# A change to a kernel

A Trainium2 kernel in raw Bass. Each change is traced through the code before it is run; then its result is given, and at the end why.

## The inputs

From the reference program:

~~~python
D_MODEL = 1024
BATCH = 1
SEQ = 128
DEPTH = 2
DEC_BATCH = 1
DEC_SEQ = 512
PAST_LEN = 128
GRID_W = 64
POOL_WINDOWS = (2, 4, 8, 16)
POOL_GROUPS = 4
POOL_GC = 128
POOL_WIDTH = POOL_GROUPS * POOL_GC
NA_HEADS = 8
NA_HEAD_DIM = 64
NA_WIDTH = NA_HEADS * NA_HEAD_DIM
NA_WIN_ROWS = 8
NA_WIN_COLS = 16
MLA_HEADS = 8
MLA_NOPE_DIM = 64
MLA_ROPE_DIM = 32
MLA_V_DIM = 64
MLA_QK_DIM = MLA_NOPE_DIM + MLA_ROPE_DIM
MLA_Q_LORA = 384
MLA_KV_LORA = 256
MLA_WIDTH = MLA_HEADS * MLA_V_DIM
N_BRANCHES = 3
BRANCH_WIDTH = 512
IN_SPLIT_SIZES = (POOL_WIDTH, NA_WIDTH, NA_WIDTH, NA_WIDTH, MLA_Q_LORA, MLA_KV_LORA, MLA_ROPE_DIM, N_BRANCHES * D_MODEL)
IN_COLS = POOL_WIDTH + 3 * NA_WIDTH + MLA_Q_LORA + MLA_KV_LORA + MLA_ROPE_DIM + N_BRANCHES * D_MODEL
N_GROUPS = 4
EXPERTS_PER_GROUP = 4
N_EXPERTS = N_GROUPS * EXPERTS_PER_GROUP
TOP_K = 2
EXPERT_FF = 256
ROPE_BASE = 10000.0
EPS = 1e-6
Q_BLOCK = 128
NEG_INF = -1e30
kernel_name = 'hybrid_diffusion_prefix_step'
~~~

The reference program's inputs, by name, type and shape:

~~~text
x_prompt: float32 [1, 128, 1024]
x_sample: float32 [1, 512, 1024]
cache_na_k: float32 [1, 2, 128, 8, 64]
cache_na_v: float32 [1, 2, 128, 8, 64]
cache_mla_ckv: float32 [1, 2, 128, 256]
cache_mla_kpe: float32 [1, 2, 128, 32]
c: float32 [1, 1024]
c_ctx: float32 [1024]
w_mod: float32 [2, 1024, 6144]
b_mod: float32 [2, 6144]
g_pre_mix: float32 [2, 1024]
g_post_mix: float32 [2, 1024]
g_pre_ffn: float32 [2, 1024]
g_post_ffn: float32 [2, 1024]
w_in: float32 [2, 1024, 5792]
w_pool: float32 [2, 4, 128, 128]
pool_scale: float32 [2, 512]
na_rpb: float32 [2, 8, 15, 31]
mla_q_norm: float32 [2, 384]
mla_w_uq: float32 [2, 384, 768]
mla_kv_norm: float32 [2, 256]
mla_w_ukv: float32 [2, 256, 1024]
w_branch: float32 [2, 3, 512, 1024]
w_out: float32 [2, 1024, 1024]
w_group_router: float32 [2, 1024, 4]
w_expert_router: float32 [2, 1024, 16]
w_exp_gate: float32 [2, 16, 1024, 256]
w_exp_up: float32 [2, 16, 1024, 256]
w_exp_down: float32 [2, 16, 256, 1024]
~~~

## The kernel

This version passes the check below. Parts that the changes do not touch are left out, as marked.

~~~python
import concourse.bass as bass
from concourse import mybir
from contextlib import ExitStack
F32 = mybir.dt.float32
F32R = mybir.dt.float32r
U32 = mybir.dt.uint32
ALU = mybir.AluOpType
ACT = mybir.ActivationFunctionType
AX_X = mybir.AxisListType.X
ds = bass.ds
P = 128
D = 1024
KD = D // P
N_CTX, N_LAT = 128, 512
T = N_CTX + N_LAT
TT = T // P
N_CACHE = 128
KEYS = T + N_CACHE
KT = KEYS // P
DEPTH = 2
# ... lines 21 to 23 left out
NH, HD = 8, 64
NM = NH * HD // P
RD = 32
QKD = HD + RD
QL, KVL = 384, 256
QT, KVT = QL // P, KVL // P
LOW = QL + KVL + RD
MOD = 6 * D
NMOD = MOD // 512
# ... lines 33 to 41 left out
BLOCK = P
NB = (2 * T + NE * (BLOCK - 1)) // BLOCK
NB += NB % 2
NEG = -1e30
LEAST = -3e38
U_AT, NQ_AT, NK_AT, NV_AT, LOW_AT, G_AT = 0, 512, 1024, 1536, 2048, 2048 + LOW
NPAIR = 3
NSLOT = 3
# ... lines 50 to 62 stand in the diff
def mod_before(n):
    return n - 1 if n < N_IN else n - 2 if n >= N_IN + 2 else None
def plan_jobs():
    jobs = [("xt", t) for t in range(TT)]
    jobs += [("nk", m) for m in range(NM)] + [("nv", a, t) for a in range(2) for t in range(TT)]
    jobs += [("nq", m) for m in range(NM)] + [("u", m) for m in range(NM)]
    for t in range(TT):
        jobs.append(("low", t))
# ... lines 71 to 88 stand in the diff
    return jobs + TAIL
HALVES = [(("nk",), a, ("nk", 2 * a + 1)) for a in range(2)] + [(("nv",), a, ("nv", a, TT - 1)) for a in range(2)]
HALVES += [((kind,), a, (kind, 2 * a + 1)) for kind in ("nq", "u") for a in range(2)]
N_WIN = len(HALVES)
HALVES += [(("gate", c, n), a, ("gate", 4 * c + 2 * a + 1, n)) for c in range(2) for n in range(3) for a in range(2)]
HALF_OF = {(key, a): i for i, (key, a, _) in enumerate(HALVES)}
def plan_chunks():
    def mods(a, b):
# ... lines 97 to 103 stand in the diff
    chunks += [(("out", 0), ("y", TT - 1)), (("out", 1), ("y", TT - 1))] + mods(N_IN, NMOD)
    return chunks
def bass_hybrid_step(nc, x0, k_cache_t, v_cache, ckv_cache_t, kpe_cache_t, c_t, mod_aux, w_mod, w_in, w_pool,
                     pool_scale, rpb_rows, q_norm, kv_norm, w_uq, w_ukv, w_branch, w_out, w_router,
                     w_gate, w_up, w_down, consts, zeros,
                     x_res, o_nk_t, o_nv, o_ckv_t, o_kpe):
    jobs, chunks = plan_jobs(), plan_chunks()
    PAIR_OF = {key: i % NPAIR for i, key in enumerate(jobs)}
    USE_OF = {key: i // NPAIR + 1 for i, key in enumerate(jobs)}
    SLOT_OF = {key: i % NSLOT for i, (key, _) in enumerate(chunks)}
    FILL_OF = {key: i // NSLOT + 1 for i, (key, _) in enumerate(chunks)}
    with ExitStack() as ctx:
        sems = []
        def sem(name):
            s = ctx.enter_context(nc.semaphore(name))
            sems.append(s)
            return s
        def sb(name, shape, dt=F32):
            return ctx.enter_context(nc.sbuf_tensor(name, shape, dt))
# ... lines 123 to 129 left out
        NQ_W, T_W, NK_W, NV_W = NM * T, NH * DR * GW, NM * KEYS, KT * 512
        R1_W = NQ_W + T_W + NK_W + NV_W
        r1, r1_r = twins("r1", R1_W)
        PART = KD * 256
        mid, mid_r = twins("mid", 4 * PART)
        LOW_W = QT * T + KVT * KEYS
# ... lines 136 to 143 left out
        def view(buf, at, n, **kw):
            v = buf[:, at:at + n]
            if kw:
                (name, size), = kw.items()
                v = v.rearrange(f"p ({name} z) -> p {name} z", **{name: size})
            return v
        low_t = view(mid, 0, LOW_W)
        kpeT = view(mid, LOW_W, KEYS)
        low_tm = view(mid, LOW_W + KEYS, 2 * LOW)
        pp = view(mid, LOW_W + KEYS + 2 * LOW, 4 * T)
# ... lines 154 to 162 left out
        nqT = view(r1, 0, NQ_W, m=NM)
        tb = view(r1, NQ_W, T_W, h=NH)
        nkT = view(r1, NQ_W + T_W, NK_W, m=NM)
        nv = view(r1, NQ_W + T_W + NK_W, NV_W, t=KT)
        qT = view(r1, 0, NH * T, h=NH)
        kT = view(r1, NH * T, NH * KEYS, h=NH)
        vm = view(r1, NH * T + NH * KEYS, KT * 512, t=KT)
        assert NH * T + NH * KEYS + KT * 512 <= R1_W
        cqT = view(low_t, 0, QT * T, k=QT)
        ckvT = view(low_t, QT * T, KVT * KEYS, k=KVT)
# ... lines 173 to 178 stand in the diff
        sum_b = view(ysT, NM * T + PADT, PADT)
        mergedT = view(hT, 0, KD * T, k=KD)
        yT[0] = view(r1, 2 * KD * T, NM * T, m=NM)
        sig = view(r1, (2 * KD + NM) * T, 2 * T, a=2)
        prod = view(r1, (2 * KD + NM + 2) * T, 2 * T, a=2)
        x2 = view(r1, KD * T, TT * D, t=TT)
        gb1 = view(u_sb, 0, 2 * D, a=2)
        bc2 = view(r1, 0, 4 * D, a=4)
        yb = view(pp, 0, 2 * D, a=2)
        h2 = view(ysT, 0, TT * D, t=TT)
# ... lines 189 to 199 stand in the diff
        pro_aux = view(r1, SLOT, 4 * 1024, a=4)
        pro_st = view(r1, 2 * SLOT, 4 * 512, a=4)
        xg = view(r1, 0, 2 * D, a=2)
        xgT = view(r1, 2 * D, 2 * D, a=2)
        yo = view(r1, 10 * D, 2 * D, a=2)
        sil = view(r1, 12 * D, 2 * FF, a=2)
        hid = view(r1, 12 * D + 2 * FF, 2 * FF, a=2)
        gb2 = view(u_sb, 0, 2 * D, a=2)
        picks = [view(ysT, 2 * t * D, 2 * D, a=2) if t < 2 else view(r1, (0, 2, 10)[t - 2] * D, 2 * D, a=2) for t in range(TT)]
        assert 10 * D >= 2 * KD * T and 12 * D + 4 * FF <= R1_W
        at = 0
# ... lines 211 to 217 left out
        ident, tri, ones = const("ident"), const("tri"), const("ones")
# ... lines 219 to 221 left out
        sm_at = [0]
        def sm(n):
            a = sm_at[0]
            sm_at[0] += n
            assert sm_at[0] <= 1000
            return small[:, a:a + n]
        ss, rs, rstd = sm(8), sm(8), sm(8)
# ... lines 229 to 234 stand in the diff
        LG = NG + NE
        lg = sm(TT * LG).rearrange("p (t n) -> p t n", t=TT)
        def smt(n):
            return sm(TT * n).rearrange("p (t n) -> p t n", t=TT)
        gmax, gsum, gate1, gate2, m1, m2 = smt(1), smt(1), smt(1), smt(1), smt(1), smt(1)
        e4, oh_g, el, oh1, oh2, w4 = smt(4), smt(4), smt(4), smt(4), smt(4), smt(4)
        ch1, ch2, chs = smt(NE), smt(NE), smt(NE)
# ... lines 242 to 255 left out
        pair = [ctx.enter_context(nc.psum_tensor(f"pair{i}", [P, 1024], F32)) for i in range(NPAIR)]
        opair = ctx.enter_context(nc.psum_tensor("opair", [P, 1024], F32))
        MID = 512 - T // 2
# ... lines 259 to 265 left out
        consts_in, x_copied, ids_zeroed, list_zeroed, rows_zeroed, cv_in, cv_ready = (
            ctx.enter_context(nc.semaphore(n)) for n in ("consts_in", "x_copied", "ids_zeroed", "list_zeroed", "rows_zeroed", "cv_in", "cv_ready"))
        pro_in = [ctx.enter_context(nc.semaphore(f"pro_in{i}")) for i in range(4)]
        pro_aux_in, pro_filled, pro_step, pro_rows, pro_stored = (
            ctx.enter_context(nc.semaphore(n)) for n in ("pro_aux_in", "pro_filled", "pro_step", "pro_rows", "pro_stored"))
        layer_done = ctx.enter_context(nc.semaphore("layer_done"))
        go = {e: ctx.enter_context(nc.semaphore("go_" + e)) for e in ("pe", "act", "dve", "pool")}
        filled = [sem(f"filled{i}") for i in range(NPAIR)]
        freed = [sem(f"freed{i}") for i in range(NPAIR)]
        landed = [sem(f"landed{i}") for i in range(NSLOT)]
        aux_in = [sem(f"aux_in{i}") for i in range(2)]
        mod_row, bc_in, x_in = sem("mod_row"), sem("bc_in"), [sem(f"x_in{i}") for i in range(TT)]
        mod_stored = [sem(f"mod_stored{i}") for i in range(2)]
        bias_in, bias_masked, caches_in, small_in, kpe_in = (sem(n) for n in ("bias_in", "bias_masked", "caches_in", "small_in", "kpe_in"))
        pooled, pool_step, kpe_copied = (sem(n) for n in ("pooled", "pool_step", "kpe_copied"))
        dve_step, act_step = sem("dve_step"), sem("act_step")
        ms_ready, root_ready = sem("ms_ready"), sem("root_ready")
        sq_ready, h_ready = sem("sq_ready"), sem("h_ready")
        high_ready, parts_ready, h_high_ready, h_parts_ready, g_high_ready, g_parts_ready = (
            sem(n) for n in ("high_ready", "parts_ready", "h_high_ready", "h_parts_ready", "g_high_ready", "g_parts_ready"))
# ... lines 286 to 291 stand in the diff
        routed_a, routed_b, chosen, slots_ready, list_in, blocks_ready = (
            sem(n) for n in ("routed_a", "routed_b", "chosen", "slots_ready", "list_in", "blocks_ready"))
        scattered, id_ready, ran_on = sem("scattered"), sem("id_ready"), sem("ran_on")
        xg_in = [sem(f"xg_in{i}") for i in range(2)]
        picked = [sem(f"picked{i}") for i in range(TT)]
        up_in = [sem(f"up_in{i}") for i in range(2)]
        down_in = [sem(f"down_in{i}") for i in range(2)]
        t_filled, t_freed, h_filled, sil_ready, hid_ready, y_filled, y_read = (
            sem(n) for n in ("t_filled", "t_freed", "h_filled", "sil_ready", "hid_ready", "y_filled", "y_read"))
        yo_stored = [sem(f"yo_stored{i}") for i in range(2)]
        mixed, x_stored, sq3, ms3, root3 = (sem(n) for n in ("mixed", "x_stored", "sq3", "ms3", "root3"))
        def pair_for(eng, key):
            if USE_OF[key] > 1:
                eng.wait_ge(freed[PAIR_OF[key]], USE_OF[key] - 1)
            return pair[PAIR_OF[key]]
        def await_job(eng, key):
            eng.wait_ge(filled[PAIR_OF[key]], USE_OF[key])
            return pair[PAIR_OF[key]]
        def await_read(eng, key):
            eng.wait_ge(freed[PAIR_OF[key]], USE_OF[key])
# ... lines 312 to 315 left out
        def await_mod_stored(eng, n):
            eng.wait_ge(mod_stored[n % 2], 16 * (n // 2 + 1))
        block = ctx.enter_context(nc.Block())
        @block.sync
        def _(sp):
# ... lines 321 to 328 left out
            with sp.Fori(0, DEPTH) as L:
# ... lines 330 to 355 left out
                def store_mods(upto):
                    while stored[0] <= upto:
# ... lines 358 to 360 left out
                        sp.dma_start(mod_rows[:, j * 512:(j + 1) * 512], modst[n][0:2]).then_inc(mod_stored[n % 2], 16)
# ... lines 362 to 368 left out
                for i, (key, _) in enumerate(chunks):
                    if i >= NSLOT:
# ... lines 371 to 373 left out
                        else:
                            await_job(sp, last_reader)
                        if before[0] == "mod":
                            store_mods(before[1])
                    if key[0] == "mod":
                        n = key[1]
                        j, ahead = MODS[n]
                        if mod_before(n) is not None:
# ... lines 382 to 388 stand in the diff
                            await_mod_stored(sp, n - 1)
                            await_job(sp, ("gate", KD - 1, 2))
                        sp.dma_start(aux[n][0:2], mod_aux[ds((L + ahead) % DEPTH, 1)][:, j:j + 1].rearrange("a b r n -> (a b r) n"))\
                            .then_inc(aux_in[n % 2], 16)
                    s = src(key)
                    k, n = s.shape[1], s.shape[2]
                    dst = view(ring, SLOT_OF[key] * SLOT, k * n, k=k)
# ... lines 396 to 403 left out
                n_pairs = sp.value_load(pair_count[0:1], min_val=1, max_val=NB // 2)
                await_job(sp, ("mod", NMOD - 2))
                with sp.Fori(0, n_pairs) as it:
                    for s in range(2):
                        if s:
                            await_job(sp, ("mod", NMOD - 1))
# ... lines 410 to 427 left out
        def _(act):
# ... lines 429 to 431 left out
            with act.Fori(0, DEPTH) as L:
# ... lines 433 to 485 left out
                act.dma_start(ckvT[:, :, T:KEYS], layer(ckv_cache_t).rearrange("a (k p) t -> p (a k) t", p=P)).then_inc(caches_in, 16)
                act.dma_start(kpeT[HD:QKD, T:KEYS], layer(kpe_cache_t).rearrange("a p t -> p (a t)")).then_inc(caches_in, 16)
# ... lines 488 to 491 left out
                for t in range(TT):
                    ps = await_job(act, ("low", t))
                    nc.scalar.activation(pp[:, 0:QL], ps[:, LMID:LMID + QL], ACT.Square,
                                         accum_out=ss2[:, 2 * t:2 * t + 1])
                    nc.scalar.activation(pp[:, QL:QL + KVL], ps[:, LMID + QL:LMID + QL + KVL], ACT.Square,
                                         accum_out=ss2[:, 2 * t + 1:2 * t + 2]).then_inc(low_sq, 1)
                    if t >= 2:
                        await_job(act, ("lowt", t - 2))
                        if t == 2:
                            act.wait_ge(kpe_out, 16)
                    nc.scalar.copy(ltm[:, t % 2, :], ps[:, LMID:LMID + LOW]).then_inc(freed[PAIR_OF[("low", t)]], 1)
                    if t == 0:
                        await_read(act, ("low", 0))
                        act.dma_start(layer(o_kpe).rearrange("a p n -> p (a n)"), ltm[:, 0, QL + KVL:LOW]).then_inc(kpe_out, 16)
                    act.wait_ge(low_ms, t + 1)
                    nc.scalar.activation(rs2[:, 2 * t:2 * t + 2], rs2[:, 2 * t:2 * t + 2], ACT.Sqrt).then_inc(low_root, 1)
                await_read(act, ("lowt", 0))
# ... lines 509 to 536 stand in the diff
                for t in range(KT):
                    ps = await_job(act, ("vm", t))
                    nc.scalar.copy(vm[:, t, :], ps[:, 0:512]).then_inc(freed[PAIR_OF[("vm", t)]], 1)
                for h in range(NH):
                    ps = await_job(act, ("kn", h))
                    nc.scalar.copy(kT[0:HD, h, :], ps[0:HD, KMID:KMID + KEYS]).then_inc(freed[PAIR_OF[("kn", h)]], 1)
# ... lines 543 to 554 stand in the diff
                    ps = await_job(act, ("gate", m, n))
                    if i >= 2:
                        await_read(act, ("branch", *MERGE[i - 2]))
                    nc.scalar.activation(sig[:, i % 2, :], ps[:, MID:MID + T], ACT.Sigmoid)\
                        .then_inc(freed[PAIR_OF[("gate", m, n)]], 1)
                    if i % 2 and N_WIN + 2 + i // 2 < len(HALVES):
# ... lines 561 to 566 stand in the diff
                def tail_transposed(t):
                    ps = await_job(act, ("ht", t))
                    if t >= 2:
                        await_job(act, ("lg", t - 2))
                    nc.scalar.copy(h2T[:, t % 2, :], ps[:, :]).then_inc(freed[PAIR_OF[("ht", t)]], 1)
                def root(t, count):
                    act.wait_ge(ms3, count)
                    nc.scalar.activation(rs[:, t:t + 1], rs[:, t:t + 1], ACT.Sqrt).then_inc(root3, 1)
                for t in range(TT):
                    ps = await_job(act, ("y", t))
                    if t >= 2:
                        act.wait_ge(x2_new, t - 1)
                    nc.scalar.activation(yb[:, t % 2, :], ps[:, :], ACT.Square, accum_out=ss[:, t:t + 1]).then_inc(sq3, 1)
# ... lines 580 to 583 left out
                    nc.scalar.activation(squares, x2[:, t, :], ACT.Square,
                                         accum_out=ss[:, t:t + 1]).then_inc(sq3, 1)
# ... lines 586 to 604 left out
                n_pairs = act.value_load(pair_count[0:1], min_val=1, max_val=NB // 2)
# ... lines 606 to 614 left out
                for t in range(TT):
                    act.wait_ge(mixed, t + 1)
                    nc.scalar.activation(hT[:, (t % 2) * D:(t % 2 + 1) * D], picks[t][:, 0, :], ACT.Square,
                                         accum_out=ss[:, t:t + 1]).then_inc(sq3, 1)
# ... lines 619 to 627 left out
        def _(dve):
# ... lines 629 to 639 left out
            with dve.Fori(0, DEPTH) as L:
                steps = [0]
                def link(ins):
                    ins.then_inc(dve_step, 1)
                    steps[0] += 1
                    dve.wait_ge(dve_step, steps[0])
                def mod_rows_of(n):
                    ps = await_job(dve, ("mod", n))
                    dve.wait_ge(aux_in[n % 2], 16 * (n // 2 + 1))
                    if mod_before(n) is not None:
                        await_mod_stored(dve, mod_before(n))
                    one = 1.0 if MODS[n][0] // 2 in (1, 4) else 0.0
                    V.scalar_tensor_tensor(out=modst[n][0:2], in0=ps[0:2, 0:512], scalar=one, in1=aux[n][0:2, 0:512],
                                           op0=ALU.add, op1=ALU.add).then_inc(freed[PAIR_OF[("mod", n)]], 1)
                    await_read(dve, ("mod", n))
                    V.tensor_tensor(modst[n][0:2], modst[n][0:2], aux[n][0:2, 512:1024], ALU.mult).then_inc(mod_row, 1)
# ... lines 656 to 678 left out
                        V.tensor_copy(nv[:, t, a * 256:(a + 1) * 256], ps[:, 0:256]).then_inc(freed[PAIR_OF[("nv", a, t)]], 1)
# ... lines 680 to 699 left out
                for t in range(TT):
                    dve.wait_ge(low_sq, t + 1)
                    V.tensor_scalar(rs2[:, 2 * t:2 * t + 1], ss2[:, 2 * t:2 * t + 1], 1.0 / QL, EPS, ALU.mult, ALU.add)
                    V.tensor_scalar(rs2[:, 2 * t + 1:2 * t + 2], ss2[:, 2 * t + 1:2 * t + 2], 1.0 / KVL, EPS,
                                    ALU.mult, ALU.add).then_inc(low_ms, 1)
                    dve.wait_ge(low_root, t + 1)
                    link(V.reciprocal(rstd2[:, 2 * t:2 * t + 2], rs2[:, 2 * t:2 * t + 2]))
                    await_read(dve, ("low", t))
                    tm = ltm[:, t % 2, :]
                    V.tensor_scalar(tm[:, 0:QL], tm[:, 0:QL], rstd2[:, 2 * t:2 * t + 1], None, ALU.mult)
                    last = V.tensor_scalar(tm[:, QL:QL + KVL], tm[:, QL:QL + KVL], rstd2[:, 2 * t + 1:2 * t + 2],
                                           None, ALU.mult)
                    if t:
# ... lines 713 to 715 left out
                        r4 = rot.rearrange("p (a j f) -> p a j f", a=2, j=2)
                        V.tensor_tensor(r4[:, :, 0, :], k4[:, :, 1, :], s4[:, :, 0, :], ALU.mult)
                        link(V.tensor_tensor(r4[:, :, 1, :], k4[:, :, 0, :], s4[:, :, 1, :], ALU.mult))
                        link(V.tensor_tensor(kp, kp, const("cos")[:, (t - 1) * RD:t * RD], ALU.mult))
                        last = V.tensor_tensor(kp, kp, rot, ALU.add)
                    last.then_inc(low_scaled, 1)
                    if t:
# ... lines 723 to 733 stand in the diff
                            V.tensor_tensor_reduce(probs[i % 3][:, 0:N_LAT], ps[:, MID:MID + N_LAT],
                                                   tb[:, h, r0 * GW:r0 * GW + N_LAT], 1.0, LEAST,
                                                   ALU.add, ALU.max, mxs[i % 2][:, 0:1])
                            V.tensor_scalar(probs[i % 3][:, N_LAT:T], ps[:, MID + N_LAT:MID + T], 1.0, LEAST,
                                            ALU.mult, ALU.max, accum_out=mxs[i % 2][:, 1:2])\
                                .then_inc(freed[PAIR_OF[(kind + "s", i)]], 1)
                            await_read(dve, (kind + "s", i))
# ... lines 741 to 778 stand in the diff
                    V.tensor_copy(qT[0:QKD, h, 0:N_CTX], ps[0:QKD, MID:MID + N_CTX])
                    V.tensor_copy(qT[0:HD, h, N_CTX:T], ps[0:HD, lat])
                    V.tensor_tensor(qT[HD:QKD, h, N_CTX:T], ps[HD:QKD, lat], const("rope")[HD:QKD], ALU.mult)
                    V.tensor_tensor(swapped[HD:QKD], ps[QKD:P, lat], const("rope")[QKD:P], ALU.mult)\
                        .then_inc(freed[PAIR_OF[("qm", h)]], 1)
                    await_read(dve, ("qm", h))
# ... lines 785 to 791 stand in the diff
                for i, (m, n) in enumerate(MERGE):
                    ps = await_job(dve, ("branch", m, n))
                    await_read(dve, ("gate", m, n))
                    out = mergedT[:, m, :] if n == 0 else prod[:, i % 2, :]
                    V.tensor_tensor(out, ps[:, MID:MID + T], sig[:, i % 2, :], ALU.mult)\
                        .then_inc(freed[PAIR_OF[("branch", m, n)]], 1)
                    if n:
                        await_read(dve, ("branch", m, n))
# ... lines 800 to 804 left out
                def inverse_root(t, count):
                    dve.wait_ge(sq3, count)
                    V.tensor_scalar(rs[:, t:t + 1], ss[:, t:t + 1], 1.0 / D, EPS, ALU.mult, ALU.add).then_inc(ms3, 1)
                    dve.wait_ge(root3, count)
                    link(V.reciprocal(rstd[:, t:t + 1], rs[:, t:t + 1]))
                def logits(t):
                    ps = await_job(dve, ("lg", t))
                    V.tensor_copy(lg[:, t, :], ps[:, 0:LG]).then_inc(freed[PAIR_OF[("lg", t)]], 1)
# ... lines 813 to 885 left out
                for t in range(TT):
                    last = V.scalar_tensor_tensor(out=slots[:, t, :], in0=blk_start, scalar=float(BLOCK),
# ... lines 888 to 915 left out
                n_pairs = dve.value_load(pair_count[0:1], min_val=2, max_val=NB // 2)
# ... lines 917 to 946 left out
        def _(pool):
# ... lines 948 to 959 left out
            with pool.Fori(0, DEPTH) as L:
                steps = [0]
                def link(ins):
                    ins.then_inc(pool_step, 1)
                    steps[0] += 1
                    pool.wait_ge(pool_step, steps[0])
# ... lines 966 to 1010 left out
                n_pairs = pool.value_load(pair_count[0:1], min_val=1, max_val=NB // 2)
# ... lines 1012 to 1036 left out
        def _(pe):
            pe.wait_ge(cv_ready, 1)
            pe.wait_ge(consts_in, 16)
            for i in range(4):
                pe.wait_ge(pro_in[i], 16)
                for k in range(KD):
                    last = nc.tensor.matmul(pair[i // 2][0:2, (i % 2) * 512:(i % 2 + 1) * 512], cvec[:, k, :],
# ... lines 1044 to 1046 left out
            with pe.Fori(0, DEPTH) as L:
# ... lines 1048 to 1050 left out
                def mm(out, lhsT, rhs, first, last):
                    return nc.tensor.matmul(out, lhsT, rhs, start=first, stop=last, skip_group_check=True)
                def channels(key, w, c0, kt, rhs, width, at_, rows=P):
                    ps = pair_for(pe, key)
                    half = width // 2
                    for j in range(2):
                        for k in range(kt):
                            last = mm(ps[0:rows, at_ + j * half:at_ + (j + 1) * half], w[:, k, c0:c0 + rows],
# ... lines 1059 to 1068 left out
                def channels_split(key, i, c0, pieces):
                    pe.wait_ge(parts_ready, i + 1)
                    ps = pair_for(pe, key)
                    for a, n, parts_at in pieces:
                        for k in range(KD):
                            w = [x[i % 2][:, k, c0:c0 + P] for x in (w_high, w_low)]
                            last = three_products(ps[:, a:a + n], w, parts_at(k), k == 0, k == KD - 1)
                    last.then_inc(filled[PAIR_OF[key]], 1)
                def tokens(key, parts, kt, lhs, t):
                    ps = pair_for(pe, key)
                    for w, a, n in parts:
                        for k in range(kt):
                            last = mm(ps[:, a:a + n], lhs[:, k, t * P:(t + 1) * P], w[:, k, :], k == 0, k == kt - 1)
                    last.then_inc(filled[PAIR_OF[key]], 1)
                def turned(key, pieces):
                    ps = pair_for(pe, key)
                    for s, a in pieces:
                        last = nc.tensor.transpose(ps[0:s.shape[1], a:a + P], s, ident)
                    last.then_inc(filled[PAIR_OF[key]], 1)
                def modulate(n):
                    w = chunk(("mod", n), KD, 512)
                    ps = pair_for(pe, ("mod", n))
                    for k in range(KD):
                        last = mm(ps[0:2, 0:512], cvec[:, k, :], w[:, k, :], k == 0, k == KD - 1)
                    last.then_inc(filled[PAIR_OF[("mod", n)]], 1)
# ... lines 1094 to 1099 left out
                for a in range(2):
                    pe.wait_ge(parts_ready, 3 + a)
                    for t in range(TT):
                        ps = pair_for(pe, ("nv", a, t))
                        for k in range(KD):
                            last = three_products(ps[:, 0:256], [x[:, t, k * P:(k + 1) * P] for x in (h_high, h_low)],
                                                  [x[a][:, k, :] for x in (w_high, w_low)], k == 0, k == KD - 1)
                        last.then_inc(filled[PAIR_OF[("nv", a, t)]], 1)
# ... lines 1108 to 1111 left out
                await_read(pe, ("xt", TT - 1))
                wa, wb = chunk(("low", 0), KD, LOW // 2), chunk(("low", 1), KD, LOW // 2)
                def low_transposes(t):
                    pe.wait_ge(low_scaled, t + 1)
                    tm = ltm[:, t % 2, :]
                    pieces = [(tm[:, k * P:(k + 1) * P], k * P) for k in range(QT + KVT)]
                    pieces.append((tm[:, QL + KVL - HD:LOW], QL + KVL))
                    turned(("lowt", t), pieces)
                for t in range(TT):
                    tokens(("low", t), [(wa, LMID, LOW // 2), (wb, 512, LOW // 2)], KD, h_t, t)
                    if t:
# ... lines 1123 to 1176 stand in the diff
                    tokens(("vm", t), [(w[:, :, 512:1024], 0, 512)], KVT, ckvT, t)
                for h in range(NH):
                    channels(("kn", h), w, h * HD, KVT, ckvT, KEYS, KMID, rows=HD)
                w = chunk(("uq",), QT, 1024)
                for h in range(NH):
                    channels(("qm", h), w, h * P, QT, cqT, T, MID)
# ... lines 1183 to 1189 stand in the diff
                    ps = pair_for(pe, ("pool", g))
                    wg = wpool_sb[:, g * P:(g + 1) * P]
                    mm(ps[:, 1024 - T:512], wg, u_pad[:, g, C_AT:C_AT + N_CTX], True, True)
                    mm(ps[:, 512:1024], wg, u_pad[:, g, L_AT:L_AT + N_LAT], True, True)\
                        .then_inc(filled[PAIR_OF[("pool", g)]], 1)
                for m, n in MERGE:
                    if m % 4 == 0:
# ... lines 1197 to 1200 left out
                    if n == 0 and m == 0:
                        await_read(pe, ("pool", NM - 1))
                    if n == 2 and m == 0:
                        pe.wait_ge(o_freed, 2 * NM)
# ... lines 1205 to 1212 left out
                def tail_logits(t):
                    await_read(pe, ("ht", t))
                    ps = pair_for(pe, ("lg", t))
                    for k in range(KD):
                        last = mm(ps[:, 0:LG], h2T[:, t % 2, k * P:(k + 1) * P], router_sb[:, k * LG:(k + 1) * LG],
# ... lines 1218 to 1236 left out
                n_pairs = pe.value_load(pair_count[0:1], min_val=2, max_val=NB // 2)
                def gathered(b, s, rnd):
                    pe.wait_ge(xg_in[s], rnd * 16 + 16)
                    pe.wait_ge(t_freed, b + 1)
                    for k in range(KD):
                        last = nc.tensor.transpose(pair[0][:, k * P:(k + 1) * P], xg[:, s, k * P:(k + 1) * P], ident)
                    last.then_inc(t_filled, 1)
                def up(b, s, rnd):
# ... lines 1245 to 1247 left out
                    for j in range(2 * FT):
                        w = w13[s][:, (j // FT) * 2048:(j // FT + 1) * 2048].rearrange("p (k f) -> p k f", k=KD)
                        for k in range(KD):
                            last = mm(pair[1][:, s * 512 + j * P:s * 512 + (j + 1) * P],
# ... lines 1252 to 1254 left out
                def down(b, s, rnd):
# ... lines 1256 to 1259 left out
                    for j in range(2):
                        for k in range(FT):
                            last = mm(out[:, j * 512:(j + 1) * 512], hid[:, s, k * P:(k + 1) * P],
# ... lines 1263 to 1282 left out
def kernel(**inputs):
# ... lines 1284 to 1298 left out
    aux = np.stack([a["b_mod"].reshape(DEPTH, NMOD, 512), gains.reshape(DEPTH, NMOD, 512)], 2).reshape(DEPTH, NMOD, 1, 1024)
# ... lines 1300 to 1308 left out
    uq = a["mla_w_uq"].reshape(DEPTH, QL, NH, QKD)
    rope = uq[..., HD:].reshape(DEPTH, QL, NH, 2, 2, RD // 4)
    ar["w_uq"] = np.concatenate([uq, rope[..., ::-1, :].reshape(DEPTH, QL, NH, RD)], -1).reshape(DEPTH, QL, NH * P)
    ukv = a["mla_w_ukv"].reshape(DEPTH, KVL, NH, 2, HD)
# ... lines 1313 to 1323 left out
    inv = 10000.0 ** (-np.arange(nf, dtype=f) / nf)
# ... lines 1325 to 1360 left out
~~~

## The check

Each version is built for the chip and then run in the instruction-level simulator with its race detector on. The run must end, and the outputs must be finite and agree with the reference within bounds. A version can fail by a data race, a semaphore race, a deadlock, NaN or inf, wrong values, a read of memory that it has not written, or a refusal by the build. The simulator fills memory that was never written with NaN and refuses most reads of bytes that still belong to an earlier tile.

## Change 1, to the kernel above

~~~diff
--- before.py
+++ after.py
@@ -50,13 +50,12 @@
 SLOT = 4096
 LAG_PT, LAG_PV = 2, 3
 def attention_steps():
-    return [(h, t) for h in range(NH) for t in range(TT)]
+    return [(h, t) for h in range(NH) for t in range(1, TT)]
 MERGE = [(m, n) for c in range(2) for n in range(3) for m in range(4 * c, 4 * c + 4)]
 CONST_COLS = [("ident", P), ("tri", P), ("ones", P), ("mask", GW), ("rope", N_LAT), ("cos", 4 * RD), ("sin", 4 * RD),
               ("rev", TT * EG), ("tok", TT), ("blk", NB), ("edge", 4 * 16)]
 MODS = [(j, 0) for j in range(4, NMOD)] + [(j, 1) for j in range(4)]
-N_IN = 6
-MOD_AT = {("na", 1, 0): 0, ("na", 3, 0): 1, ("na", 5, 0): 2, ("na", 7, 0): 3, ("ml", 1, 0): 4, ("ml", 3, 0): 5}
+N_NA, N_ML, N_IN = 2, 4, 6
 TAIL = [("y", 0), ("y", 1), ("ht", 0), ("y", 2), ("lg", 0), ("ht", 1), ("y", 3), ("lg", 1), ("ht", 2), ("y", 4),
         ("lg", 2), ("ht", 3), ("mod", 6), ("lg", 3), ("ht", 4), ("mod", 7), ("lg", 4), ("mod", 8), ("mod", 9),
         ("cnt", 0), ("mod", 10), ("mod", 11)]
@@ -71,18 +70,18 @@
         if t:
             jobs.append(("lowt", t - 1))
     jobs.append(("lowt", TT - 1))
-    def attention(kind):
+    def attention(kind, n_mod):
+        jobs.extend([(kind + "c", 0), ("mod", n_mod), (kind + "c", 1), (kind + "s", 0), ("mod", n_mod + 1), (kind + "c", 2)])
         units = attention_steps()
         for i in range(len(units) + LAG_PV):
-            if i < len(units):
+            if 0 < i < len(units):
                 jobs.append((kind + "s", i))
-                if (kind, *units[i]) in MOD_AT:
-                    jobs.append(("mod", MOD_AT[(kind, *units[i])]))
             if 0 <= i - LAG_PT < len(units):
                 jobs.append((kind + "t", i - LAG_PT))
-    attention("na")
+    attention("na", 0)
     jobs += [("vm", t) for t in range(KT)] + [("kn", h) for h in range(NH)] + [("qm", h) for h in range(NH)]
-    attention("ml")
+    attention("ml", N_NA)
+    jobs += [("mod", n) for n in range(N_ML, N_IN)]
     jobs += [("pool", g) for g in range(NM)]
     for m, n in MERGE:
         jobs += [("gate", m, n), ("branch", m, n)]
@@ -97,7 +96,7 @@
         return [(("mod", n), ("mod", n)) for n in range(a, b)]
     chunks = [((kind,), None) for kind in ("nk", "nv", "nq", "u")]
     chunks += [(("low", 0), ("low", TT - 1)), (("low", 1), ("low", TT - 1))]
-    chunks += mods(0, 4) + [(("ukv",), ("kn", NH - 1)), (("uq",), ("qm", NH - 1))] + mods(4, N_IN)
+    chunks += mods(0, N_NA) + [(("ukv",), ("kn", NH - 1)), (("uq",), ("qm", NH - 1))] + mods(N_NA, N_IN)
     for c in range(2):
         for n in range(3):
             chunks += [(("gate", c, n), None), (("branch", c, n), ("branch", 4 * c + 3, n))]
@@ -173,6 +172,7 @@
         ltm = view(low_tm, 0, 2 * LOW, a=2)
         probs = [view(pp, 0, T), view(pp, T, T), view(low_tm, 0, T)]
         probT = [view(pp, 2 * T, T), view(pp, 3 * T, T)]
+        c_probs, c_probT = view(pp, 0, NH * P, h=NH), view(pp, 2 * T, NH * P, h=NH)
         yT = [None, view(ysT, 0, NM * T, m=NM), view(ysT, NM * T, NM * T, m=NM)]
         u_pad = view(u_sb, 0, NM * PADT, m=NM)
         sum_a = view(ysT, NM * T, PADT)
@@ -189,11 +189,12 @@
         h2T = view(low_t, 0, 2 * D, a=2)
         squares = view(r1, 4 * D, D)
         tail = (2 * KD + NM + 4) * T
-        assert NH * T + NH * KEYS + KT * 512 + 1024 <= R1_W and tail + 512 <= R1_W
+        st_ml = view(r1, NH * T + NH * KEYS + KT * 512, 512)
+        assert NH * T + NH * KEYS + KT * 512 + 512 + 1024 <= R1_W and tail + 512 <= R1_W
         aux_na, aux_ml = view(ysT, NM * T + 2 * PADT, 1024), view(r1, R1_W - 1024, 1024)
         st_in = view(low_tm, T, 512)
-        aux = [aux_na] * 4 + [aux_ml] * 2 + [view(low_tm, 0, 1024), view(low_t, 2 * D, 1024)] * 3
-        modst = [st_in] * N_IN + [view(r1, tail, 512), view(pp, 2 * D, 512)] * 3
+        aux = [aux_na] * N_NA + [aux_ml] * (N_IN - N_NA) + [view(low_tm, 0, 1024), view(low_t, 2 * D, 1024)] * 3
+        modst = [st_in] * N_NA + [st_ml] * (N_IN - N_NA) + [view(r1, tail, 512), view(pp, 2 * D, 512)] * 3
         w13 = [view(ring, (1 - s) * 6144, 4096) for s in range(2)]
         w2s = [view(ring, (1 - s) * 6144 + 4096, 2048) for s in range(2)]
         pro_w = [view(ring, i * SLOT, SLOT, k=KD) for i in range(3)] + [view(r1, 0, SLOT, k=KD)]
@@ -229,6 +230,7 @@
         ss2, rs2, rstd2 = sm(12), sm(12), sm(12)
         mx, negm, rsum, rinv = sm(2), sm(1), sm(3), sm(2)
         mxs = [mx, sm(2)]
+        c_max, c_sum, c_inv = sm(NH), sm(NH), sm(NH)
         negms = [negm] + [sm(1) for _ in range(2)]
         rsums = [rsum[:, i:i + 1] for i in range(3)]
         cvraw = sm(2 * KD)
@@ -286,6 +288,7 @@
         low_sq, low_ms, low_root, low_scaled = sem("low_sq"), sem("low_ms"), sem("low_root"), sem("low_scaled")
         caches_out, kpe_out = sem("caches_out"), sem("kpe_out")
         q_ready = sem("q_ready")
+        c_shifted, c_exped, c_scaled = sem("c_shifted"), sem("c_exped"), sem("c_scaled")
         biased, exped, scaled, pv_done, o_freed = (sem(n) for n in ("biased", "exped", "scaled", "pv_done", "o_freed"))
         merged, x2_in, gb_in, bc2_in = sem("merged"), sem("x2_in"), sem("gb_in"), sem("bc2_in")
         x2_new, h2_ready, h2_stored = sem("x2_new"), sem("h2_ready"), sem("h2_stored")
@@ -382,7 +385,7 @@
                             store_mods(mod_before(n))
                         if n == 0:
                             await_job(sp, ("u", NM - 1))
-                        if n == 4:
+                        if n == N_NA:
                             sp.wait_ge(o_freed, NM)
                         if n == N_IN:
                             store_mods(n - 1)
@@ -509,28 +512,31 @@
                 act.dma_start(layer(o_ckv_t).rearrange("a (k p) t -> p (a k) t", p=P), ckvT[:, :, 0:N_CTX]).then_inc(caches_out, 16)
                 units = attention_steps()
                 def attention(kind, base):
+                    scale = 1.0 if kind == "na" else QKD ** -0.5
+                    act.wait_ge(c_shifted, 1 + base // len(units))
+                    nc.scalar.activation(c_probs, c_probs, ACT.Exp, scale=scale).then_inc(c_exped, 1)
+                    ps = await_job(act, (kind + "c", 1))
+                    nc.scalar.copy(c_probT, ps[:, :].rearrange("p (h c) -> p h c", h=NH)).then_inc(freed[PAIR_OF[(kind + "c", 1)]], 1)
                     for i in range(len(units) + LAG_PV):
                         j = i - LAG_PT
                         if 0 <= j < len(units):
-                            n = T if units[j][1] else P
                             ps = await_job(act, (kind + "t", j))
+                            if j == 0:
+                                await_job(act, (kind + "c", 2))
                             if j >= 2:
                                 act.wait_ge(pv_done, base + j - 1)
-                            nc.scalar.copy(probT[j % 2][:, 0:n], ps[:, 0:n]).then_inc(freed[PAIR_OF[(kind + "t", j)]], 1)
+                            nc.scalar.copy(probT[j % 2], ps[:, 0:T]).then_inc(freed[PAIR_OF[(kind + "t", j)]], 1)
                         if i < len(units):
-                            t = units[i][1]
-                            n = T if t else P
                             act.wait_ge(biased, base + i + 1)
-                            if kind == "na" and t:
-                                nc.scalar.activation(probs[i % 3][:, 0:n], probs[i % 3][:, 0:n], ACT.Exp,
+                            if kind == "na":
+                                nc.scalar.activation(probs[i % 3], probs[i % 3], ACT.Exp,
                                                      bias=negms[i % 3], accum_out=rsums[i % 3]).then_inc(exped, 1)
                             else:
                                 ps = pair[PAIR_OF[(kind + "s", i)]]
                                 if i >= 3:
                                     await_job(act, (kind + "t", i - 3))
-                                nc.scalar.activation(probs[i % 3][:, 0:n], ps[:, MID:MID + n], ACT.Exp,
-                                                     bias=negms[i % 3], scale=1.0 if kind == "na" else QKD ** -0.5,
-                                                     accum_out=rsums[i % 3])\
+                                nc.scalar.activation(probs[i % 3], ps[:, MID:MID + T], ACT.Exp,
+                                                     bias=negms[i % 3], scale=scale, accum_out=rsums[i % 3])\
                                     .then_inc(freed[PAIR_OF[(kind + "s", i)]], 1)
                 attention("na", 0)
                 act.wait_ge(caches_out, 48)
@@ -543,12 +549,11 @@
                 attention("ml", len(units))
                 split_high(N_WIN)
                 act.wait_ge(pv_done, 2 * len(units))
-                for n in (N_IN - 2, N_IN - 1):
-                    await_mod_stored(act, n)
                 split_high(N_WIN + 1)
                 for g in range(NM):
                     ps = await_job(act, ("pool", g))
                     nc.scalar.mul(yT[0][:, g, :], ps[:, 1024 - T:1024], psc[:, g:g + 1]).then_inc(freed[PAIR_OF[("pool", g)]], 1)
+                await_mod_stored(act, 1)
                 for g in range(2):
                     act.dma_start(gb1[:, g, :], mod_rows[g:g + 1, 2 * D:3 * D].partition_broadcast(P)).then_inc(gb_in, 16)
                 for i, (m, n) in enumerate(MERGE):
@@ -561,6 +566,8 @@
                         split_high(N_WIN + 2 + i // 2)
                 await_job(act, ("gate", KD - 1, 2))
                 act.dma_start(x2, x_res.rearrange("(t p) d -> p t d", p=P)).then_inc(x2_in, 16)
+                for n in (N_IN - 2, N_IN - 1):
+                    await_mod_stored(act, n)
                 for g in range(2):
                     act.dma_start(bc2[:, 2 * g, :], mod_rows[g:g + 1, 4 * D:5 * D].partition_broadcast(P)).then_inc(bc2_in, 16)
                     act.dma_start(bc2[:, 2 * g + 1, :], mod_rows[g:g + 1, 3 * D:4 * D].partition_broadcast(P)).then_inc(bc2_in, 16)
@@ -723,11 +730,12 @@
                         low_transposed(t - 1)
                 low_transposed(TT - 1)
                 units = attention_steps()
-                def attention(kind, base):
+                def attention(kind, base, n_mod):
+                    n = 1 if kind == "na" else 2
                     def maxima(i):
                         h, t = units[i]
                         ps = await_job(dve, (kind + "s", i))
-                        if kind == "na" and t:
+                        if kind == "na":
                             if i >= 3:
                                 await_job(dve, (kind + "t", i - 3))
                             r0 = 6 - 2 * (t - 1)
@@ -741,38 +749,49 @@
                             V.tensor_scalar(negms[i % 3], mxs[i % 2][:, 0:1], mxs[i % 2][:, 1:2], -1.0,
                                             ALU.max, ALU.mult).then_inc(biased, 1)
                         else:
-                            n = T if t else P
-                            link(V.reduce_max(mxs[i % 2][:, 0:1], ps[:, MID:MID + n], AX_X))
-                            V.tensor_scalar(negms[i % 3], mxs[i % 2][:, 0:1], -1.0 if kind == "na" else -QKD ** -0.5,
+                            link(V.reduce_max(mxs[i % 2][:, 0:1], ps[:, MID:MID + T], AX_X))
+                            V.tensor_scalar(negms[i % 3], mxs[i % 2][:, 0:1], -QKD ** -0.5,
                                             None, ALU.mult).then_inc(biased, 1)
                     def normalise(i):
-                        n = T if units[i][1] else P
-                        h, t = units[i]
-                        if kind == "na" and t:
-                            dve.wait_ge(exped, h * (TT - 1) + t)
+                        if kind == "na":
+                            dve.wait_ge(exped, i + 1)
                         else:
                             await_read(dve, (kind + "s", i))
                         inv = rinv[:, i % 2:i % 2 + 1]
                         link(V.reciprocal(inv, rsums[i % 3]))
-                        V.tensor_scalar(probs[i % 3][:, 0:n], probs[i % 3][:, 0:n], inv, None, ALU.mult)\
-                            .then_inc(scaled, 1)
+                        V.tensor_scalar(probs[i % 3], probs[i % 3], inv, None, ALU.mult).then_inc(scaled, 1)
+                    def by_head(v):
+                        return v.unsqueeze(2).to_broadcast([P, NH, P])
+                    ps = await_job(dve, (kind + "c", 0))[:, :].rearrange("p (h c) -> p h c", h=NH)
+                    link(V.reduce_max(c_max, ps, AX_X))
+                    V.tensor_tensor(c_probs, ps, by_head(c_max), ALU.subtract).then_inc(freed[PAIR_OF[(kind + "c", 0)]], 1)
+                    await_read(dve, (kind + "c", 0))
+                    dve.sem_inc(c_shifted, 1)
+                    dve.wait_ge(c_exped, n)
+                    link(V.tensor_reduce(c_sum, c_probs, AX_X, ALU.add))
+                    link(V.reciprocal(c_inv, c_sum))
+                    V.tensor_tensor(c_probs, c_probs, by_head(c_inv), ALU.mult).then_inc(c_scaled, 1)
+                    mod_rows_of(n_mod)
+                    await_job(dve, (kind + "c", 1))
                     for i in range(len(units) + LAG_PV):
                         if i < len(units):
                             maxima(i)
+                        if i == 0:
+                            mod_rows_of(n_mod + 1)
+                            ps = await_job(dve, (kind + "c", 2))
+                            if n == 2:
+                                dve.wait_ge(pooled, NM)
+                            V.tensor_copy(yT[n][:, :, 0:P], ps[:, 0:NM * P].rearrange("p (m c) -> p m c", m=NM))\
+                                .then_inc(freed[PAIR_OF[(kind + "c", 2)]], 1)
                         if 0 <= i - 1 < len(units):
                             normalise(i - 1)
-                        if i < len(units) and (kind, *units[i]) in MOD_AT:
-                            mod_rows_of(MOD_AT[(kind, *units[i])])
                         done = i - LAG_PV
-                        if done >= 0 and done % (2 * TT) == 2 * TT - 1:
-                            m = done // (2 * TT)
-                            n = 1 if kind == "na" else 2
+                        if done >= 0 and done % 8 == 7:
+                            m = done // 8
                             dve.wait_ge(pv_done, base + done + 1)
-                            if n == 2 and m == 0:
-                                dve.wait_ge(pooled, NM)
-                            V.tensor_copy(yT[n][:, m, :], opair[:, 0:T]).then_inc(o_freed, 1)
+                            V.tensor_copy(yT[n][:, m, P:T], opair[:, m % 2 * 512:(m % 2 + 1) * 512]).then_inc(o_freed, 1)
                 dve.wait_ge(bias_masked, 1)
-                attention("na", 0)
+                attention("na", 0, 0)
                 for h in range(NH):
                     ps = await_job(dve, ("qm", h))
                     lat = slice(MID + N_CTX, MID + T)
@@ -785,7 +804,10 @@
                     V.tensor_tensor(qT[HD:QKD, h, N_CTX:T], qT[HD:QKD, h, N_CTX:T], swapped[HD:QKD], ALU.add)\
                         .then_inc(q_ready, 1)
                     dve.wait_ge(q_ready, h + 1)
-                attention("ml", len(units))
+                attention("ml", len(units), N_NA)
+                for n in range(N_ML, N_IN):
+                    mod_rows_of(n)
+                await_mod_stored(dve, N_IN - 1)
                 for i in range(N_WIN, N_WIN + 2):
                     split_low(i)
                 dve.wait_ge(g_parts_ready, KD)
@@ -1123,54 +1145,63 @@
                         low_transposes(t - 1)
                 low_transposes(TT - 1)
                 units = attention_steps()
-                def attention(kind, base):
-                    n_pairs = NM * (kind == "ml")
+                def attention(kind, base, n_mod):
+                    v = nv if kind == "na" else vm
+                    def operands(h, queries):
+                        if kind == "na":
+                            m, p0 = h // 2, HD * (h % 2)
+                            return nqT[p0:p0 + HD, m, queries], nkT[p0:p0 + HD, m, :]
+                        return qT[0:QKD, h, queries], kT[0:QKD, h, :]
                     def scores(i):
                         h, t = units[i]
                         ps = pair_for(pe, (kind + "s", i))
-                        if kind == "na":
-                            m, p0 = h // 2, HD * (h % 2)
-                            q, k = nqT[p0:p0 + HD, m, t * P:(t + 1) * P], nkT[p0:p0 + HD, m, :]
-                        else:
-                            q, k = qT[0:QKD, h, t * P:(t + 1) * P], kT[0:QKD, h, :]
-                        if t == 0:
-                            last = mm(ps[:, MID:MID + P], q, k[:, 0:P], True, True)
-                        else:
-                            for j in range(2):
-                                last = mm(ps[:, MID + j * (T // 2):MID + (j + 1) * (T // 2)], q,
-                                          k[:, P + j * (T // 2):P + (j + 1) * (T // 2)], True, True)
+                        q, k = operands(h, slice(t * P, (t + 1) * P))
+                        for j in range(2):
+                            last = mm(ps[:, MID + j * (T // 2):MID + (j + 1) * (T // 2)], q,
+                                      k[:, P + j * (T // 2):P + (j + 1) * (T // 2)], True, True)
                         last.then_inc(filled[PAIR_OF[(kind + "s", i)]], 1)
                     def transposes(i):
                         pe.wait_ge(scaled, base + i + 1)
-                        n = TT if units[i][1] else 1
-                        ps = pair_for(pe, (kind + "t", i))
-                        for j in range(n):
-                            last = nc.tensor.transpose(ps[:, j * P:(j + 1) * P], probs[i % 3][:, j * P:(j + 1) * P], ident)
-                        last.then_inc(filled[PAIR_OF[(kind + "t", i)]], 1)
+                        turned((kind + "t", i), [(probs[i % 3][:, j * P:(j + 1) * P], j * P) for j in range(TT)])
                     def values(i):
                         h, t = units[i]
                         await_read(pe, (kind + "t", i))
-                        v = nv if kind == "na" else vm
-                        p0, m = HD * (h % 2), n_pairs + h // 2
-                        if i % (2 * TT) == 0 and m:
-                            pe.wait_ge(o_freed, m)
-                        keys = range(1, KT) if t else range(0, 1)
-                        for j, kt in enumerate(keys):
-                            last = mm(opair[p0:p0 + HD, t * P:(t + 1) * P], v[:, kt, h * HD:(h + 1) * HD],
-                                      probT[i % 2][:, j * P:(j + 1) * P], j == 0, j == len(keys) - 1)
+                        p0, m = HD * (h % 2), base // 8 + h // 2
+                        if i % 8 == 0 and m >= 2:
+                            pe.wait_ge(o_freed, m - 1)
+                        for j in range(TT):
+                            last = mm(opair[p0:p0 + HD, m % 2 * 512 + (t - 1) * P:m % 2 * 512 + t * P],
+                                      v[:, j + 1, h * HD:(h + 1) * HD], probT[i % 2][:, j * P:(j + 1) * P], j == 0, j == TT - 1)
                         last.then_inc(pv_done, 1)
+                    def c_at(h):
+                        return h % 2 * NM + h // 2
+                    ps = pair_for(pe, (kind + "c", 0))
+                    for h in range(NH):
+                        q, k = operands(h, slice(0, P))
+                        last = mm(ps[:, c_at(h) * P:(c_at(h) + 1) * P], q, k[:, 0:P], True, True)
+                    last.then_inc(filled[PAIR_OF[(kind + "c", 0)]], 1)
+                    modulate(n_mod)
+                    pe.wait_ge(c_scaled, 1 + base // len(units))
+                    turned((kind + "c", 1), [(c_probs[:, h, :], h * P) for h in range(NH)])
+                    scores(0)
+                    modulate(n_mod + 1)
+                    await_read(pe, (kind + "c", 1))
+                    ps = pair_for(pe, (kind + "c", 2))
+                    for h in range(NH):
+                        p0, m = HD * (h % 2), h // 2
+                        last = mm(ps[p0:p0 + HD, m * P:(m + 1) * P], v[:, 0, h * HD:(h + 1) * HD],
+                                  c_probT[:, c_at(h), :], True, True)
+                    last.then_inc(filled[PAIR_OF[(kind + "c", 2)]], 1)
                     for i in range(len(units) + LAG_PV):
-                        if i < len(units):
+                        if 0 < i < len(units):
                             scores(i)
-                            if (kind, *units[i]) in MOD_AT:
-                                modulate(MOD_AT[(kind, *units[i])])
                         if 0 <= i - LAG_PT < len(units):
                             transposes(i - LAG_PT)
                         if 0 <= i - LAG_PV < len(units):
                             values(i - LAG_PV)
                 pe.wait_ge(caches_in, 64)
                 await_read(pe, ("u", NM - 1))
-                attention("na", 0)
+                attention("na", 0, 0)
                 await_read(pe, ("lowt", TT - 1))
                 w = chunk(("ukv",), KVT, 1024)
                 for t in range(KT):
@@ -1183,7 +1214,9 @@
                 await_read(pe, ("kn", NH - 1))
                 pe.wait_ge(q_ready, NH)
                 pe.wait_ge(kpe_copied, NH)
-                attention("ml", len(units))
+                attention("ml", len(units), N_NA)
+                for n in range(N_ML, N_IN):
+                    modulate(n)
                 pe.wait_ge(small_in, 80)
                 pe.wait_ge(pooled, NM)
                 for g in range(NM):
~~~

### Trace

1. Inventory in diff order.
- `attention_steps` drops t = 0: 32 units per kind. `MOD_AT` goes; `N_NA, N_ML, N_IN = 2, 4, 6`.
- `plan_jobs`: each attention starts c0, mod, c1, s0, mod, c2. Mods 4 and 5 follow ml.
- `plan_chunks`: mods 0–1, ukv, uq, mods 2–5.
- Views: `c_probs` is pp 0–1024 and `c_probT` is pp 1280–2304. New `st_ml`; aux and modst are redistributed.
- Small tiles `c_max, c_sum, c_inv`; semaphores `c_shifted, c_exped, c_scaled`.
- SP: the `o_freed` wait moves to n == 2.
- ACT: context Exp, c1 copy, uniform widths, and moved mod_stored waits.
- DVE: batched context softmax, mods, c2 copy into `yT[n][:, :, 0:P]`, and opair read by bank.
- PE: c0, c1, c2, scores and values by bank, modulate calls.

2. Does PE order match the job list? Jobs: c0, mod n, c1, s0, mod n+1, c2, s1, s2, t0. PE: c0, `modulate(n_mod)`, `turned(c,1)`, `scores(0)`, `modulate(n_mod + 1)`, c2, then `if 0 < i` gives s1, then s2, t0. They are identical. The last trip, i = 34, holds only values(31). With three pairs a, b, c: c0 a, mod b, c1 c, s0 a (c0 freed), mod b, c2 c (c1 freed), s1 a, s2 b, t0 c.

3. Can the opening deadlock? DVE reduces and subtracts c0, frees it, then does `sem_inc(c_shifted)`. ACT exps and increments `c_exped`. DVE scales and increments `c_scaled`, then does mod n, already issued by PE before its `c_scaled` wait. c1 is filled; ACT copies and frees it. s0 needs only c0 freed. mod n+1 needs mod n freed, which DVE did before `maxima(0)`. c2 needs ACT's c1 copy, which waits for nothing later. Wait values are 1 and 2 (`1 + base // 32`, and n = 1, 2). The semaphores come from `sem`, so they sit in the same `sems` list as the others. No cycle.

4. Is `c_shifted` a premature signal? It is a sequencer operation, but `await_read(dve, (kind + "c", 0))` precedes it and waits on the subtract's own completion increment. The read-after-write pairs max, sum and reciprocal go through `link`. Closed.

5. SBUF reuse in pp. `c_probs` covers probs[0] and part of probs[1]. Their next writers are DVE `maxima(0)` in na and ACT's exp in ml; both follow filled(c1), hence the transposes. `c_probT` covers probT[0] and most of probT[1]. ACT's copy for j = 0 adds `await_job(act, (kind + "c", 2))`, and j = 1 follows on ACT. On entering ml, c0's fill follows every na matmul, since matmuls complete in program order. In na, ACT's squares of pp 0–640 precede `low_sq`, `low_scaled` and the last low transposes. No overlap is left open.

6. PSUM for c0. The na heads use input partitions 0 or 64, thus different row tiles, and the Trainium skill's PSUM page forbids two row tiles writing one bank together. `c_at(h) = h % 2 * 4 + h // 2` puts heads 0, 2, 4, 6 in columns 0–511 and odd heads in 512–1023. Banks are separated by row tile. c2 uses K = 128, column tiles 0 and 64, and 512 columns in one bank; every product is a single start/stop matmul, so cleared bits harm nothing.

7. Head order. Position c_at(h) is kept through max, exp, inverse, transpose and the read `c_probT[:, c_at(h), :]`. Output partition p0 and block m match `yT[n][:, m, 0:P]`. Key tile 0 feeds context; tiles 1–5 feed latents via `v[:, j + 1, ...]`. The scale is applied after subtracting the raw maximum, equal to the old bias form.

8. opair. Pair m uses bank m % 2. At m = 2 PE waits `o_freed >= 1`; at m = 4 (ml start) it waits 3; at m = 7 it waits 6. Each is the copy of pair m−2. DVE reads bank m % 2 after `pv_done = base + done + 1`, done = 7, 15, 23, 31, while PE may write only the other bank. The old one-step wait would have been stricter, but the bank split makes it unneeded. Total `o_freed` is 8 = 2·NM. Five-matmul groups run one after another, so start flags cut no open sum.

9. Counts: `exped` i+1 reaches 32 in na and was h·4+t before, the same number. `scaled`, `biased`, `pv_done` rise 32 per kind with base 0 and 32. `j >= 2` waits base+j−1, meaning values(j−2). Good.

10. Space for `st_ml`: NH·T = 5120, NH·KEYS = 6144, KT·512 = 3072, so it starts at 14336 and ends at 14848; plus 1024 makes 15872. R1_W is 2560 + 512·DR + 3072 + 3072. DR is unseen, but reading `tb` at r0 = 6 for 512 columns needs 14 rows, giving at least 15872. The assert holds, exactly at DR = 14, and aux_ml does not overlap st_ml.

11. Who else uses those bytes? Before: nv. `st_ml` is written after ml c0, behind all na values; aux_ml is filled after `o_freed >= NM`. After: `prod` is r1 14080–15360, overlapping both. DVE writes it in MERGE, after `await_mod_stored(dve, N_IN - 1)`. `sig` ends at 14080, below st_ml. vm ends at 14336.

12. Ring and SP. Fills: mod0 slot 0, mod1 slot 1, ukv 2, uq 0, mod2 1, mod3 2, mod4 0, mod5 1, gate 2. uq waits for mod0, mod3 for ("kn",7), mod4 for ("qm",7); each occurs before PE needs the new chunk. mod3 also needs mod2 stored, done in ml's opening. DVE's wait for mod 5 stored: SP reaches `store_mods(5)` at chunk 16, after gate and branch refills that wait only for mod3 and mod4. No circle.

13. Removed ACT waits before `split_high(N_WIN + 1)`: st_in (low_tm 640–1152) now serves only mods 0 and 1. DVE's `mod_rows_of(2)` waits for mod 1's store, and ACT's ml `biased` wait follows that. The gb1 read, columns 2D–3D, is j = 4, 5, mods 0 and 1; `await_mod_stored(act, 1)` gives 1 and, through DVE, 0. bc2 reads j = 6–9, mods 2–5; waits on 4 and 5 precede it. Covered.

14. st_in against kpe's store of ltm columns 640–672: ACT waited `kpe_out` at t == 2. yT[2]'s earlier c2 write waits `pooled`; aux_na, overlapping it, was last used by mod 1. The Pool body is left out, so whether `pooled` can depend on ml is unseen; it was awaited inside ml already. The small area grows by 24 columns and its total cannot be formed. The Trainium skill does not say anything on the argument order of `tensor_reduce`.

15. Weighing: no fault stands. The riskiest new access is `st_ml` under `prod`, closed by `await_mod_stored(dve, N_IN - 1)`; second is `c_probT` under probT, closed by the c2 wait at j == 0. Remaining doubt lies in unseen Pool lines and small-area totals. The forecast is that the version passes.

Verdict before the run: it passes the check (chance of passing: 84 in 100).

### Result

The version passed the check.

## Why change 1 passed

A near version failed with a data race:

~~~text
PsumBankConflict: PSUM bank conflict (core 0): PE WRITE(pair1) and the earlier PE WRITE(pair1) both use PSUM bank 2, partitions 0-31, and nothing orders them: the earlier instruction is PE instruction #999 and engine PE is only synchronized with PE instructions through #986. PSUM collision: two Tensor Engine matmuls from different row tiles (stationary operands at SBUF partitions 0 and 64, tiling mode 64x128) write the same PSUM bank quadrant (partitions 0-127 and 0-127) without ordering. The PE array runs different row tiles of one tiling mode concurrently; on trn2 this is NRT error 1004 (PSUM_COLLISION) at 4 or more fp32 columns per matmul and silently wrong sums at 1-2 columns.
[cut]
~~~

From that version to this one:

~~~diff
--- before.py
+++ after.py
@@ -1174,8 +1174,10 @@
                                       v[:, j + 1, h * HD:(h + 1) * HD], probT[i % 2][:, j * P:(j + 1) * P], j == 0, j == TT - 1)
                         last.then_inc(pv_done, 1)
+                    def c_at(h):
+                        return h % 2 * NM + h // 2
                     ps = pair_for(pe, (kind + "c", 0))
                     for h in range(NH):
                         q, k = operands(h, slice(0, P))
-                        last = mm(ps[:, h * P:(h + 1) * P], q, k[:, 0:P], True, True)
+                        last = mm(ps[:, c_at(h) * P:(c_at(h) + 1) * P], q, k[:, 0:P], True, True)
                     last.then_inc(filled[PAIR_OF[(kind + "c", 0)]], 1)
                     modulate(n_mod)
@@ -1188,5 +1190,6 @@
                     for h in range(NH):
                         p0, m = HD * (h % 2), h // 2
-                        last = mm(ps[p0:p0 + HD, m * P:(m + 1) * P], v[:, 0, h * HD:(h + 1) * HD], c_probT[:, h, :], True, True)
+                        last = mm(ps[p0:p0 + HD, m * P:(m + 1) * P], v[:, 0, h * HD:(h + 1) * HD],
+                                  c_probT[:, c_at(h), :], True, True)
                     last.then_inc(filled[PAIR_OF[(kind + "c", 2)]], 1)
                     for i in range(len(units) + LAG_PV):
~~~

The place where this version could most easily break is the batched context scores in `("na" + "c", 0)`. `operands` takes even heads from partition 0 and odd heads from partition 64, so consecutive matmuls use different row tiles, with no wait between them. The rule comes from the Trainium skill's PSUM page, and the message agrees: different row tiles of one tiling mode may not write one bank quadrant at once.

The passing line is `ps[:, c_at(h) * P:(c_at(h) + 1) * P]` with `c_at(h) = h % 2 * NM + h // 2`. Heads 0, 2, 4, 6 take columns 0 to 511 and heads 1, 3, 5, 7 take columns 512 to 1023. Each 2 KiB bank holds 512 fp32 columns, so each bank sees one row tile.

The near version wrote `ps[:, h * P:(h + 1) * P]`, which puts heads 0 to 3 in one bank and so mixes both row tiles. Its message reports this: `pair1`, bank 2, stationary operands at partitions 0 and 64, tiling mode 64x128. The pair of heads is not named; it is likely two neighbouring heads of the na context scores. In ml every operand starts at partition 0, so this clash does not arise there.

The permutation stays correct because the softmax works per block and the value matmul reads `c_probT[:, c_at(h), :]`.

On a chip. No chip run of this version is shown, and a pass in the simulator leaves that open.

The trace in hindsight. The forecast was right. Step 6 decided it: it named partitions 0 and 64, the row-tile rule and the two 512-column banks; step 7 closed the matching read. Recounted and correct: `st_ml` from 14336 to 14848, `prod` from 14080 to 15360, the `o_freed` waits of 1, 3 and 6, and the refill order of the ring. The pass settles, for the simulator, step 14's doubts about the unseen Pool body, the small-area total and the argument order of `tensor_reduce`. It also settles step 10's assert, which rested on an unseen `DR` bounded from `r0 = 6`.

To carry over. When per-head matmuls whose operands start at different SBUF partitions are batched into one PSUM tile, list row tile against bank for each head, and check that every later read uses the same head placement.
